# A change to a kernel

A Trainium2 kernel in raw Bass. Each change is traced through the code before it is run; then its result is given, and at the end why.

## The inputs

From the reference program:

~~~python
D_MODEL = 1024
BATCH = 1
SEQ = 256
DEPTH = 2
CHUNK = 64
N_MIXERS = 2
ROPE_THETA = 500000.0
EPS = 1e-6
A_HEADS = 16
A_KV_HEADS = 4
A_HEAD_DIM = 64
A_ROT = A_HEAD_DIM // 4
IDX_HEADS = 8
IDX_DIM = 64
IDX_ROT = IDX_DIM // 4
IDX_TOPK_MAX = 256
IDX_WEIGHT_SCALE = (IDX_HEADS ** -0.5) * (IDX_DIM ** -0.5)
A_QBLK = CHUNK
A_IN = A_HEADS * A_HEAD_DIM + 2 * A_KV_HEADS * A_HEAD_DIM + IDX_HEADS * IDX_DIM + IDX_DIM + IDX_HEADS
B_HEADS = 16
B_NOPE = 64
B_ROPE = 32
B_V = 64
B_Q_LORA = 384
B_KV_LORA = 256
B_QBLK = 128
B_IN = B_Q_LORA + B_KV_LORA + B_ROPE
D_FF = 4 * D_MODEL
N_A = (DEPTH + 1) // 2
N_B = DEPTH // 2
N_META = 16
POOL_WINDOWS = (2, 4, 8, 16)
N_POOL_GROUPS = len(POOL_WINDOWS)
POOL_GROUP = D_MODEL // N_POOL_GROUPS
DIFF_HEAD_DIM = 64
DIFF_HEADS = D_MODEL // (2 * DIFF_HEAD_DIM)
D_FF_2 = 256 * ((8 * D_MODEL // 3 + 255) // 256)
Q_BLOCK = 128
N_POOL_LAYERS = (DEPTH + 1) // 2
N_ATTN_LAYERS = DEPTH // 2
_drawn_inputs = setup_inputs
def setup_inputs(seed=0):
    out = dict(first_inputs(seed))
    for name, value in second_inputs(seed + 1).items():
        if name != "x":
            out[name + "_2"] = value
    return out
def setup_inputs(seed=0):
    import zlib
    import numpy as np
    out = dict(_drawn_inputs(seed))
    spreads = {}
    factors = {'b_q_norm': 8.0,
     'b_kv_norm': 8.0,
     'ffn_norm_post_2': 3.556,
     'mix_norm_post_2': 2.851,
     'attn_lambda_q1_2': 5.519,
     'attn_lambda_k1_2': 5.336,
     'attn_lambda_q2_2': 7.352,
     'attn_subln_2': 5.179}
    for name, (base, spread) in spreads.items():
        noise = np.random.default_rng([zlib.crc32(name.encode()), seed]).standard_normal(out[name].shape)
        drawn = base * np.exp(spread * noise) if base else spread * noise
        out[name] = __import__('jax').numpy.asarray(drawn.astype(out[name].dtype))
    for name, factor in factors.items():
        out[name] = (out[name] * factor).astype(out[name].dtype)
    return out
~~~

## The kernel

This version passes the check below. Parts that the changes do not touch are left out, as marked.

~~~python
from contextlib import ExitStack
import math
import numpy as np
import concourse.bass as bass
from concourse import mybir
F32 = mybir.dt.float32
F32R = mybir.dt.float32r
I32 = mybir.dt.int32
ACT = mybir.ActivationFunctionType
ALU = mybir.AluOpType
AX = mybir.AxisListType
ds = bass.ds
P = 128
D = 1024
KD = D // P
SEQ = 256
META = 16
T2 = SEQ + META
# ... lines 19 to 22 left out
A_HEADS, A_KV, HD = 16, 4, 64
# ... lines 24 to 37 left out
WINDOWS = (2, 4, 8, 16)
DIFF_HEADS = 8
DIFF_SCALE = HD ** -0.5
LAMBDA_INIT = 0.8 - 0.6 * math.exp(-0.3 * 1)
# ... lines 42 to 44 left out
C_ID = 0
C_RA = C_ID + P
# ... lines 47 to 51 left out
C_ALL = C_CAUSAL + 2 * T2
VEC_A = [("attn_norm", 2 * KD), ("mlp_norm", 2 * KD), ("final_norm", KD),
         ("ffn_norm_pre_2", 4 * KD), ("ffn_norm_post_2", 4 * KD)]
VEC_B = [("mix_norm_pre_2", 2 * KD), ("mix_norm_post_2", 2 * KD), ("pool_b_2", KD), ("pool_scale_2", KD),
         ("b_q_norm", KQL), ("b_kv_norm", KKV), ("attn_subln_2", 1)]
GAIN = {}
_at = 0
for _name, _rows in VEC_A + VEC_B:
    GAIN[_name] = _at
    _at += _rows
N_VEC_A = sum(r for _, r in VEC_A)
N_VEC_B = sum(r for _, r in VEC_B)
# ... lines 64 to 105 left out
    def add(self, name, k=1):
        self.n[name] = self.n.get(name, 0) + k
        return self.n[name]
# ... lines 109 to 114 left out
def plan():
# ... lines 116 to 119 left out
    gemms = [
        Gemm("a_in", [KD * 256] * 2 + [KD * 136] + [KD * 256] * 6, 9, dmas=[1, 1, 3, 4, 4, 4, 4, 1, 1]),
# ... lines 122 to 133 left out
        g.before = dict(read)
# ... lines 135 to 141 left out
def two_blocks_kernel(nc, A, consts, window, out):
    G, SIZES, LANDED = plan()
    N_CHUNKS = len(SIZES)
    ctx = ExitStack()
    with ctx:
        def sb(name, shape, dt=F32):
            return ctx.enter_context(nc.sbuf_tensor(name, shape, dt))
        def sem(name):
            return ctx.enter_context(nc.semaphore(name))
# ... lines 151 to 161 left out
        X = place("x_state", [P, KD, T2])
        XH = place("xg_high", [P, KD, T2], F32R)
        XL = place("xg_low", [P, KD, T2], F32R)
        F = place("mixer_out", [P, KD, T2])
        cst = place("constants", [P, C_ALL])
        winv = place("window_inverse", [P, len(WINDOWS), T2])
        ones = place("ones", [P, P])
        gain = place("gains", [P, N_VEC_A + N_VEC_B])
# ... lines 170 to 172 left out
        var = place("variance", [P, T2])
# ... lines 174 to 179 left out
        lam = place("lambda_cols", [P, 8])
# ... lines 181 to 222 left out
        PAD = max(WINDOWS)
        hnP = alias("pool_in", [P, KD, PAD + T2])
        win = [alias(f"pool_sum{i}", [P, KD, PAD + T2]) for i in range(2)]
        dfP = alias("pool_diff", [P, KD, T2])
        sub[0] = region
        meta_rows = alias("meta_rows", [META, D])
        vec_rows = [alias("vector_rows_a", [N_VEC_A, P]), alias("vector_rows_b", [N_VEC_B, P])]
# ... lines 230 to 234 left out
        lrow = alias("lambda_rows", [P, 4, HD])
        lprod = alias("lambda_products", [P, 2, HD])
        xrows = F[:].rearrange("p k t -> p (k t)")[:, 0:2 * D].rearrange("p (i d) -> p i d", i=2)
        vF = F
        ident = cst[:, C_ID:C_ID + P]
        rotA, rotB = cst[:, C_RA:C_RA + P], cst[0:B_QK, C_RB:C_RB + B_QK]
        acc = [ctx.enter_context(nc.psum_tensor(f"acc{i}", [P, 2, 512], F32)) for i in range(2)]
        sp = [ctx.enter_context(nc.psum_tensor(f"spare{i}", [P, 2, 512], F32)) for i in range(2)]
        normps = sp[1][:, 1]
# ... lines 244 to 250 stand in the diff
            q_ready k_ready c_var c_guess fg_ready pool_ready post_ready y_ready y_turned y_rows out_done""".split()
        S = {n: sem(n) for n in names}
        block = ctx.enter_context(nc.Block())
        @block.sync
        def _(sp_):
            def load_chunk(c, src, it=None, per=0, parts=None):
                if c >= 2 or it is not None:
                    sp_.wait_ge(S["w_low"], at(c - 1, it, per))
# ... lines 259 to 263 left out
                else:
# ... lines 265 to 268 left out
                    for j, (col, n) in enumerate(parts):
# ... lines 270 to 301 left out
            c, qi0 = G["a_in"].c0, Q_COLS + 2 * KV_COLS
# ... lines 303 to 314 left out
            for j, (a, b) in enumerate(((0, 256), (256, 512), (512, 672))):
# ... lines 316 to 341 left out
        def _(pool):
            pool.memset(ones[:], 1.0).then_inc(S["ones_set"], 1)
# ... lines 344 to 348 left out
        def _(pe):
# ... lines 350 to 363 left out
            def sum_squares(T, groups):
                pe.wait_ge(S["sq_read"], n.add("sq_read", groups))
                pe.matmul(normps[:, 0:T], ones[:], sqsum[:, 0:T], start=True, stop=True)\
                    .then_inc(S["norm_sum"], 1)
            def wide(g, j, T0, T, ready=None, it=None, per=0, tiles=None):
# ... lines 369 to 371 left out
                for k in range(KD):
                    if ready is not None and ready[k] is not None:
                        pe.wait_ge(*ready[k])
                    for m in range(2):
# ... lines 376 to 379 left out
                        ins = three(acc[u % 2][0:rows_, m, 0:T], *w, XH[:, k, T0:T0 + T], XL[:, k, T0:T0 + T],
                                    k == 0, k == KD - 1)
                ins.then_inc(S["w_used"], 1)
            def xg_waits(groups):
                waits = [None] * KD
                for a, b in groups:
                    waits[a] = (S["xg_ready"], n.add("xg_ready"))
# ... lines 387 to 391 left out
            def turn_rope(g, j, rows_, tiles, rot):
                u = g.u0 + j
                pe.wait_ge(S["dve_evac"], g.r0 + j + 1)
                pe.matmul(sp[0][0:rows_, u % 2, 0:tiles * SEQ], rot, ta[u % 2][0:rows_, 0:tiles, 0:SEQ],
# ... lines 396 to 438 left out
            def turn_v(g, tiles, token_tiles, src=vF):
# ... lines 440 to 442 left out
                for t0, nt in token_tiles:
                    for first in range(0, tiles, 4):
                        if q >= 4:
                            pe.wait_ge(S["v_ready"], done + q - 3)
                        for m in range(first, min(first + 4, tiles)):
                            ins = pe.transpose(sp[(q // 2) % 2][0:nt, q % 2, (m - first) * P:(m - first + 1) * P],
                                               src[:, m, t0:t0 + nt], ident)
# ... lines 450 to 452 left out
            def attention(pieces, scores, prob_tiles, values, probs_by):
                s0, t0, r0, o0 = n.get("s_read"), n.get("pt_ready"), n.get("probs"), n.get("o_read")
                def make_scores(p):
                    if p >= 2:
                        pe.wait_ge(S["s_read"], s0 + p - 1)
                    for c, (q, k) in enumerate(scores(*pieces[p])):
                        ins = pe.matmul(sp[p % 2][:, c, 0:k.shape[1]], q, k, start=True, stop=True)
                    ins.then_inc(S["s_full"], 1)
                def turn_probs(p):
# ... lines 462 to 464 left out
                    for slot, (c, k0, nk) in enumerate(prob_tiles(pieces[p][0])):
                        ins = pe.transpose(acc[0][0:nk, p % 2, slot * P:(slot + 1) * P], Pr[p % 2][:, c, k0:k0 + nk],
                                           ident)
                    ins.then_inc(S["pt_full"], 1)
                def make_out(p):
# ... lines 470 to 473 left out
                    for slot, (c, k0, nk) in enumerate(tiles):
# ... lines 475 to 491 left out
                n.add("pt_ready", N)
                n.add("o_read", N)
            def turn_out(signal, value):
                pe.wait_ge(S[signal], value)
                for i in range(2):
                    for half in range(2):
                        for k in range(4):
                            ins = pe.transpose(sp[i][:, half, k * P:(k + 1) * P],
                                               O[:, i, (4 * half + k) * P:(4 * half + k + 1) * P], ident)
                        ins.then_inc(S["o_turned"], 1)
            pe.wait_ge(S["const_in"], 16)
            pe.wait_ge(S["x_in"], 32)
            for i in range(2):
                for halfk in range(2):
                    for k in range(4):
                        ins = pe.transpose(acc[i][:, halfk, k * P:(k + 1) * P],
                                           xrows[:, i, (4 * halfk + k) * P:(4 * halfk + k + 1) * P], ident)
                    ins.then_inc(S["xrow_turned"], 1)
            pe.wait_ge(S["vec_in"], 16 * (len(VEC_A) + len(VEC_B)))
            pe.wait_ge(S["meta_in"], 16)
            for j, rows_ in enumerate((N_VEC_A, N_VEC_B)):
                pe.transpose(sp[1][:, j, 0:rows_], vec_rows[j][:, :], ident[0:rows_, 0:rows_])
            for k in range(KD):
                ins = pe.transpose(sp[0][:, 0, k * META:(k + 1) * META], meta_rows[:, k * P:(k + 1) * P],
# ... lines 516 to 521 stand in the diff
            wide(g, 1, META, SEQ)
            turn_rope(g, 0, P, 2, rotA)
            def key_and_weights(c, k, m):
                a = k * 136 + m * P
                return cols(c, a, a + (P if m == 0 else IDX_HEADS)), (P if m == 0 else IDX_HEADS)
            wide(g, 2, META, SEQ, tiles=key_and_weights)
            turn_rope(g, 1, P, 2, rotA)
            for j in range(3, 7):
# ... lines 530 to 536 left out
            for i in range(2):
                ins = pe.transpose(sp[1][:, 0, i * IDX_HEADS:(i + 1) * IDX_HEADS],
                                   wiF[0:IDX_HEADS, i * P:(i + 1) * P], ident[0:IDX_HEADS, 0:IDX_HEADS])
# ... lines 540 to 542 left out
            for q in range(8):
# ... lines 544 to 548 left out
                for c in range(2):
                    r = slice(c * HD, (c + 1) * HD)
                    ins = pe.matmul(sp[q % 2][:, c, 0:(i + 1) * P], qiA[r, m, i * P:(i + 1) * P],
# ... lines 552 to 578 left out
            def latent_unit(g, j, last, tiles, k0, KK, rows_, it=None):
                u = g.u0 + j
                wait_unit(g, j)
                for t, (dst, weights) in enumerate(tiles(u)):
                    for k in range(KK):
                        ins = three(dst, *weights(k), XH[:, k0 + k, META:META + SEQ], XL[:, k0 + k, META:META + SEQ],
# ... lines 585 to 588 left out
            for group in ((0, 2), (2, 3)):
                n.add("xg_ready")
            pe.wait_ge(S["xg_ready"], n.get("xg_ready"))
# ... lines 592 to 610 left out
            pe.wait_ge(S["xg_ready"], n.add("xg_ready"))
# ... lines 612 to 634 left out
            turn_out("o_read", n.get("o_read"))
            g = G["b_out"]
            for j in range(4):
                wide(g, j, META, SEQ, oT_waits() if j == 0 else None)
            mlp(1)
            sum_squares(SEQ, KD)
            ffn(0, 0, T2)
            sum_squares(T2, 1)
# ... lines 643 to 651 stand in the diff
                        a = (2 * j + k) * 256 + m * P
                        ins = three(acc[u % 2][:, m, 0:T2], *cols(g.c0, a, a + P), XH[:, 2 * j + k, :],
                                    XL[:, 2 * j + k, :], k == 0, k == 1)
                ins.then_inc(S["w_used" if j == 3 else "part_full"], 1)
            sum_squares(T2, 4)
            ffn(1, 0, T2)
            ffn(2, 0, T2)
            g = G["qkv"]
# ... lines 660 to 679 left out
            for i in range(2):
                for halfk in range(2):
                    for k in range(4):
                        ins = pe.transpose(acc[i][:, halfk, k * P:(k + 1) * P],
                                           X[:, 4 * halfk + k, META + i * P:META + (i + 1) * P], ident)
# ... lines 685 to 697 left out
        def _(act):
            n = Counts()
            def link(ins):
                ins.then_inc(S["act_step"], 1)
                act.wait_ge(S["act_step"], n.add("act_step"))
            def split(c, it=None, per=0):
                if c >= N_CHUNKS:
                    return
                act.wait_ge(S[f"w_landed{c % 2}"], at(LANDED[c], it, 8 * per))
                if c >= 2:
                    act.wait_ge(S["w_used"], at(c - 1, it, per))
                act.activation(whi[c % 2][:, 0:SIZES[c]], raw[c % 2][:, 0:SIZES[c]], ACT.Copy).then_inc(S["w_high"], 1)
            def high_parts(a, b, gcol, T0, T, src):
                for k in range(a, b):
                    ins = act.activation(XH[:, k, T0:T0 + T], src[:, k, T0:T0 + T], ACT.Identity,
                                         scale=gain[:, gcol + k:gcol + k + 1])
                ins.then_inc(S["xg_high"], 1)
            def make_squares(a, b, T0, T, width, src):
                act.activation(squares[:, a:b, 0:T], src[:, a:b, T0:T0 + T], ACT.Square,
                               scale=width ** -0.5).then_inc(S["sq_made"], 1)
            def xg(gcol, T0, T, waits=(1, 1, 1, 1), high=True):
                for (a, b), k in zip(PAIRS, waits):
                    if k:
                        act.wait_ge(S["x_ready"], n.add("x_ready", k))
                    if high:
                        high_parts(a, b, gcol, T0, T, X)
                    make_squares(a, b, T0, T, D, X)
                n.add("squares")
# ... lines 726 to 730 left out
            def residual(g, gcol, then):
                for j in range(4):
# ... lines 733 to 735 left out
                    make_squares(2 * j, 2 * j + 2, META, SEQ, D, X)
                n.add("squares")
                act.wait_ge(S["w_used"], g.c0 + 4)
                for a, b in PAIRS:
                    high_parts(a, b, gcol, META, SEQ, X)
                split(then)
            def root(T):
                act.wait_ge(S["var_made"], n.add("var_made"))
                link(act.activation(guess[:, 0:T], var[:, 0:T], ACT.Ln))
                act.activation(guess[:, 0:T], guess[:, 0:T], ACT.Exp, scale=-0.5).then_inc(S["guess_made"], 1)
            def mlp(layer, gcol):
                g = G[f"mlp_up{layer}"]
                def unit(j, it=None):
# ... lines 749 to 757 left out
                    act.activation(dst.rearrange("p (k t) -> p k t", k=2), tb[par][:, :, 0:SEQ], ACT.Copy)\
# ... lines 759 to 774 left out
                def unit(j, it=None):
# ... lines 776 to 778 left out
                    act.wait_ge(S["sq_read"], at(sq0 + j - 1, it, 2))
                    act.wait_ge(S["dve_evac"], at(g.r0 + j + 1, it, 2))
                    if gcol is not None:
                        dst = XH[:, j, META:] if it is None else XH[:, ds(it * 2 + j, 1), META:]
                        src = X[:, j, META:] if it is None else X[:, ds(it * 2 + j, 1), META:]
                        sc = gain[:, gcol + j:gcol + j + 1] if it is None else gain[:, ds(it * 2 + gcol + j, 1)]
                        act.activation(dst, src, ACT.Identity, scale=sc).then_inc(S["xg_high"], 1)
                    par = (sq0 + j + 1) % 2
                    src = X[:, j:j + 1, META:] if it is None else X[:, ds(it * 2 + j, 1), META:]
                    act.activation(sq[par][:, 0:1, 0:SEQ], src, ACT.Square, scale=D ** -0.5).then_inc(S["sq_made"], 1)
# ... lines 789 to 796 left out
            def post_unit(g, j, dst, bank, gcols, T, sq0, it=None, per=0):
                sem_, value = unit_full(g, j)
                act.wait_ge(sem_, at(value, it, per))
                for m, (d, gc) in enumerate(zip(dst, gcols)):
                    act.activation(d, bank[:, m, 0:T], ACT.Identity, scale=gc)
                par = (sq0 + j + 1) % 2
                if sq0 + j + 1 > 2:
                    act.wait_ge(S["sq_read"], at(sq0 + j - 1, it, per))
                act.activation(sq[par][:, 0:len(dst), 0:T], bank[:, 0:len(dst), 0:T], ACT.Square,
                               scale=D ** -0.5).then_inc(S["act_evac"], 1)
            def ffn(i, T0, T, post):
                g = G[f"ffn_up{i}"]
                h0 = n.get("up_value")
                def pair(j, it=None, first=False, last=False):
# ... lines 811 to 821 left out
                    act.activation(dst.rearrange("p (k t) -> p k t", k=2), tb[1][:, :, 0:T], ACT.Copy)\
# ... lines 823 to 832 left out
                def unit(j, it=None):
                    if j < KD - 1:
                        split(g.c0 + j + 2, it, 2)
                    gcol = GAIN["ffn_norm_post_2"] + i * KD + j
                    dst = F[:, j, T0:T0 + T] if it is None else F[:, ds(it * 2 + j, 1), T0:T0 + T]
                    gc = gain[:, gcol:gcol + 1] if it is None else gain[:, ds(it * 2 + gcol, 1)]
# ... lines 839 to 846 left out
            def copy_v(dst):
                for q, (pieces, d) in enumerate(dst):
                    act.wait_ge(S["v_turned"], n.add("v_turned"))
                    act.activation(d, pieces, ACT.Copy).then_inc(S["v_ready"], 1)
            def attention(pieces, keys, slots, outs):
# ... lines 852 to 861 left out
                def turned(p):
# ... lines 863 to 865 left out
                    for k0, k1, rows_ in slots(pieces[p][0]):
                        ins = act.activation(PT[p % 2][0:rows_, k0:k1, :], acc[0][0:rows_, p % 2, k0 * P:k1 * P]
                                             .rearrange("p (k t) -> p k t", t=P), ACT.Copy)
# ... lines 869 to 880 left out
            def out_high(gcol=None):
                for i in range(2):
                    for half_ in range(2):
                        act.wait_ge(S["o_turned"], n.add("o_turned"))
                        dst = XH[:, 4 * half_:4 * half_ + 4, META + i * P:META + (i + 1) * P]
                        src = sp[i][:, half_, :].rearrange("p (k t) -> p k t", k=4)
                        if gcol is None:
                            ins = act.activation(dst, src, ACT.Copy)
# ... lines 889 to 895 stand in the diff
                    src = A[name]
                    dims = len(src.shape)
                    flat = src if dims == 1 else src.rearrange(" ".join("abcd"[:dims]) + " -> (" +
                                                               " ".join("abcd"[:dims]) + ")")
                    act.dma_start(rows_[a:a + k, :], flat.rearrange("(k p) -> k p", p=P)).then_inc(S["vec_in"], 16)
                    a += k
# ... lines 902 to 912 stand in the diff
                act.activation(hf[:], ang[r][:], ACT.Sin, scale=0.5).then_inc(S["half_ready"], 1)
# ... lines 914 to 922 stand in the diff
            for j in range(1, 9):
                split(g.c0 + j + 2)
            copy_v([(sp[0][:, i, 0:KV_COLS], vA[:, i, :]) for i in range(2)])
            for q in range(8):
                act.wait_ge(S["idx_full"], q + 1)
                if q >= 2:
                    act.wait_ge(S["idx_read"], q - 1)
                nk = (q // 4 + 1) * P
                act.activation(Sm[q % 2][:, :, 0:nk], sp[q % 2][:, :, 0:nk], ACT.Relu).then_inc(S["idx_relu"], 1)
# ... lines 932 to 934 left out
            residual(G["a_out"], GAIN["mlp_norm"], G["mlp_up0"].c0 + 1)
            mlp(0, GAIN["attn_norm"] + KD)
# ... lines 937 to 941 left out
            act.wait_ge(S["x_ready"], n.add("x_ready"))
            latent_xg([(0, 2), (2, 3)], GAIN["b_q_norm"], B_QL)
            latent_xg([(3, 5)], GAIN["b_kv_norm"] - KQL, B_KVL)
# ... lines 945 to 951 left out
            copy_v([(sp[i][:, h, :], vB[:, i, h * 512:(h + 1) * 512]) for i in range(2) for h in range(2)])
            attention(pieces, lambda i: (i + 1) * P, lambda i: [(0, 2 * (i + 1), P)], None)
            out_high()
            residual(G["b_out"], GAIN["mlp_norm"] + KD, G["mlp_up1"].c0 + 1)
            mlp(1, None)
            root(SEQ)
            PRE, POST = GAIN["ffn_norm_pre_2"], GAIN["ffn_norm_post_2"]
            xg(PRE, 0, T2)
            split(G["ffn_up0"].c0 + 1)
            ffn(0, 0, T2, POST)
# ... lines 962 to 970 stand in the diff
                sem_, value = unit_full(g, j)
                act.wait_ge(sem_, value)
                bank = acc[(g.u0 + j) % 2]
                for m in range(2):
                    k = 2 * j + m
                    ins = act.activation(ta[j % 2][:, m, :], bank[:, m, 0:T2], ACT.Identity,
                                         scale=gain[:, GAIN["pool_scale_2"] + k:GAIN["pool_scale_2"] + k + 1],
                                         bias=gain[:, GAIN["pool_b_2"] + k:GAIN["pool_b_2"] + k + 1])
                ins.then_inc(S["act_evac"], 1)
                act.wait_ge(S["act_evac"], g.r0 + j + 1)
                for m in range(2):
                    k = 2 * j + m
                    gc = GAIN["mix_norm_post_2"] + k
                    act.activation(F[:, k, :], ta[j % 2][:, m, :], ACT.Identity, scale=gain[:, gc:gc + 1])
                par = n.add("squares") % 2
                act.wait_ge(S["sq_read"], n.get("squares") - 2)
                act.activation(sq[par][:], ta[j % 2][:], ACT.Square, scale=D ** -0.5).then_inc(S["sq_made"], 1)
            root(T2)
            xg(PRE + KD, 0, T2)
            split(G["ffn_up1"].c0 + 1)
            ffn(1, 0, T2, POST + KD)
            xg(PRE + 2 * KD, 0, T2)
            split(G["ffn_up2"].c0 + 1)
            ffn(2, 0, T2, POST + 2 * KD)
            xg(GAIN["mix_norm_pre_2"] + KD, 0, T2)
# ... lines 996 to 1001 left out
            copy_v([(sp[i % 2][0:nt, h, :], vC[0:nt, i, h * 512:(h + 1) * 512])
                    for i, nt in enumerate((P, P, META)) for h in range(2)])
            pieces = [(i, h) for h in range(DIFF_HEADS) for i in range(2)]
            def squares_of_out(p, i, h):
# ... lines 1006 to 1008 left out
                act.activation(O[:, i, h * P:(h + 1) * P], acc[1][:, p % 2, 0:P], ACT.Copy)
# ... lines 1010 to 1014 left out
            link(act.activation(guC[:], vaC[:], ACT.Ln))
            act.activation(guC[:], guC[:], ACT.Exp, scale=-0.5).then_inc(S["c_guess"], 1)
            out_high(GAIN["attn_subln_2"])
            g = G["w_o"]
            sq0 = n.get("squares")
            for j in range(4):
                if j < 3:
                    split(g.c0 + j + 2)
                gc = GAIN["mix_norm_post_2"] + KD + 2 * j
                post_unit(g, j, [F[:, 2 * j + m, META:] for m in range(2)], acc[(g.u0 + j) % 2],
                          [gain[:, gc + m:gc + m + 1] for m in range(2)], SEQ, sq0)
            n.add("squares", 4)
            root(SEQ)
            xg(PRE + 3 * KD, META, SEQ)
            split(G["ffn_up3"].c0 + 1)
            ffn(3, META, SEQ, POST + 3 * KD)
            for q in range(4):
                act.wait_ge(S["y_turned"], q + 1)
                i, h = q // 2, q % 2
                act.activation(xrows[:, i, h * 512:(h + 1) * 512], acc[i][:, h, :], ACT.Copy).then_inc(S["y_rows"], 1)
        @block.vector
        def _(dve):
            n = Counts()
            def x_done():
                dve.wait_ge(S["x_ready"], n.get("x_ready"))
            def link(ins):
                ins.then_inc(S["dve_step"], 1)
                dve.wait_ge(S["dve_step"], n.add("dve_step"))
            def split(c, it=None, per=0):
                if c >= N_CHUNKS:
                    return
                dve.wait_ge(S["w_high"], at(c + 1, it, per))
                s = slice(0, SIZES[c])
                dve.tensor_tensor(wlo[c % 2][:, s], raw[c % 2][:, s], whi[c % 2][:, s].bitcast(F32), ALU.subtract)\
                    .then_inc(S["w_low"], 1)
# ... lines 1050 to 1052 left out
            def across(v, tiles):
                return v.unsqueeze(1).to_broadcast([v.shape[0], tiles, v.shape[1]])
            def add_squares(tiles, T, made="sq_made"):
# ... lines 1056 to 1058 left out
                dve.wait_ge(S["sq_read"], q - 1)
                for t in range(tiles):
                    ins = dve.tensor_tensor(sqsum[:, 0:T], sqsum[:, 0:T], sq[q % 2][:, t, 0:T], ALU.add)
                    if t < tiles - 1:
                        link(ins)
                ins.then_inc(S["sq_read"], 1)
            def fold_squares(groups, tiles, T, first=0):
                dve.wait_ge(S["sq_made"], n.add("sq_made", groups))
                while tiles > 2:
                    up_ = tiles // 2
                    a, b = (squares[:, first + o:first + o + up_, 0:T] for o in (0, tiles - up_))
                    link(dve.tensor_tensor(a, a, b, ALU.add))
                    tiles -= up_
                a, b = (squares[:, first + o, 0:T] for o in (0, 1))
                dve.tensor_tensor(sqsum[:, 0:T], a, b, ALU.add).then_inc(S["sq_read"], 1)
                n.add("squares")
            def clear_sum():
                link(dve.memset(sqsum[:], 0.0))
            def low_parts(a, b, gcol, T0, T, src=None):
                src = src or X
                dve.wait_ge(S["xg_high"], n.add("xg_high"))
                for k in range(a, b):
                    gc = gcol + k
                    ins = dve.scalar_tensor_tensor(XL[:, k, T0:T0 + T], src[:, k, T0:T0 + T], gain[:, gc:gc + 1],
                                                   XH[:, k, T0:T0 + T].bitcast(F32), ALU.mult, ALU.subtract)
                ins.then_inc(S["xg_ready"], 1)
            def xg(gcol, T0, T, then):
                for a, b in PAIRS:
                    low_parts(a, b, gcol, T0, T)
                squares_after(then, T)
# ... lines 1089 to 1091 left out
            def variance(T):
                dve.wait_ge(S["norm_sum"], n.add("norm_sum"))
                dve.tensor_scalar(var[:, 0:T], normps[:, 0:T], EPS, None, ALU.add).then_inc(S["var_made"], 1)
# ... lines 1095 to 1097 left out
            def newton(dst, g_, v, s):
                link(dve.scalar_tensor_tensor(s, g_, -0.5, v, ALU.mult, ALU.mult))
                link(dve.tensor_tensor(s, s, g_, ALU.mult))
                link(dve.scalar_tensor_tensor(dst, s, 1.5, g_, ALU.add, ALU.mult))
            def scaled(g, j, dst, rows_, tiles, r, T, it=None, per=0, signal="dve_evac"):
                unit_wait(g, j, it, per)
                return dve.tensor_tensor(dst, acc[(g.u0 + j) % 2][0:rows_, 0:tiles, 0:T],
                                         across(r[0:rows_, 0:T], tiles), ALU.mult)
# ... lines 1106 to 1133 left out
            def mlp(layer, gcol):
                g = G[f"mlp_up{layer}"]
                def unit(j, it=None):
                    par = j % 2
                    unit_wait(g, j, it, 2)
                    dve.scalar_tensor_tensor(ta[par][:, :, 0:SEQ], acc[(g.u0 + j) % 2][:, :, 0:SEQ], 0.0,
                                             across(rstd[:, 0:SEQ], 2), ALU.max, ALU.mult).then_inc(S["dve_evac"], 1)
# ... lines 1141 to 1147 left out
                    dve.tensor_tensor(pair(HL[:, where]), tb[par][:, :, 0:SEQ], pair(HH[:, where]).bitcast(F32),
                                      ALU.subtract).then_inc(S["hid_ready"], 1)
# ... lines 1150 to 1165 left out
                def down_unit(j, it=None):
# ... lines 1167 to 1173 left out
                    dve.tensor_tensor(tile(X), tile(X), acc[(g.u0 + j) % 2][:, 0:1, 0:SEQ], ALU.add)\
                        .then_inc(S["dve_evac"], 1)
                    if gcol is not None:
                        dve.wait_ge(S["xg_high"], at(xh0 + j + 1, it, 2))
                        sc = gain[:, gcol + j:gcol + j + 1] if it is None else gain[:, ds(it * 2 + gcol + j, 1)]
                        dve.scalar_tensor_tensor(tile(XL), tile(X), sc, tile(XH).bitcast(F32), ALU.mult, ALU.subtract)\
                            .then_inc(S["xg_ready"], 1)
                    dve.wait_ge(S["sq_made"], at(sm0 + j + 1, it, 2))
                    dve.wait_ge(S["sq_read"], at(sq0 + j, it, 2))
                    dve.tensor_tensor(sqsum[:, 0:SEQ], sqsum[:, 0:SEQ], sq[(sq0 + j + 1) % 2][:, 0, 0:SEQ], ALU.add)\
                        .then_inc(S["sq_read"], 1)
# ... lines 1185 to 1193 left out
                n.add("sq_made", KD)
                if gcol is not None:
                    n.add("xg_high", KD)
            def post_norm(T0, T, signal="x_ready", gcol=None):
                for q in range(4):
                    t = ta[q % 2][:, :, 0:T]
                    link(dve.tensor_tensor(t, F[:, 2 * q:2 * q + 2, T0:T0 + T], across(rstd[:, 0:T], 2), ALU.mult))
                    x = X[:, 2 * q:2 * q + 2, T0:T0 + T]
# ... lines 1202 to 1205 left out
                if gcol is not None:
                    x_done()
                    low_parts(KD - 2, KD, gcol, T0, T)
            def ffn(i, T0, T, signal="x_ready", gcol=None):
                g = G[f"ffn_up{i}"]
                def pair(j, it=None, first=False, last=False):
                    z, e, q, a = (v[:, :, 0:T] for v in (ta[0], tb[0], ta[1], tb[1]))
                    if first:
                        variance(T)
# ... lines 1215 to 1217 left out
                    dve.tensor_tensor(z, acc[(g.u0 + j) % 2][:, :, 0:T], across(rstd[:, 0:T], 2), ALU.mult)\
# ... lines 1219 to 1222 left out
                    dve.tensor_tensor(q, e, across(rstd[:, 0:T], 2), ALU.mult).then_inc(S["dve_step"], 1)
                    dve.wait_ge(S["dve_step"], at(st0 + j // 2 + 1, it, 1))
                    unit_wait(g, j + 1, it, 2)
                    dve.tensor_tensor(a, acc[(g.u0 + j + 1) % 2][:, :, 0:T], q, ALU.mult).then_inc(S["dve_evac"], 1)
# ... lines 1227 to 1230 left out
                    where = slice(h, h + 2 * T) if it is None else ds(it * 2 * T + h, 2 * T)
                    two = lambda v: v.rearrange("p (k t) -> p k t", k=2)
                    dve.tensor_tensor(two(HL[:, where]), a, two(HH[:, where]).bitcast(F32), ALU.subtract)\
# ... lines 1234 to 1248 left out
                def unit(j, it=None):
# ... lines 1250 to 1252 left out
                    dve.wait_ge(S["sq_read"], at(sq0 + j, it, 2))
                    dve.tensor_tensor(sqsum[:, 0:T], sqsum[:, 0:T], sq[(sq0 + j + 1) % 2][:, 0, 0:T], ALU.add)\
                        .then_inc(S["sq_read"], 1)
# ... lines 1256 to 1262 left out
                variance(T)
                refine(rstd, T)
                post_norm(T0, T, signal, gcol)
            def attention(pieces, scale, keys, mask, outs, combine=None):
                s0, e0, o0 = n.get("s_full"), n.get("exp_done"), n.get("o_full")
                def scores(p):
# ... lines 1269 to 1274 left out
                    link(dve.scalar_tensor_tensor(s, sp[p % 2][:, :, 0:nk], scale, across(mask(i), 2), ALU.mult,
                                                  ALU.add))
                    dve.tensor_reduce(rowneg[:, p % 4], s, AX.X, ALU.max, negate=True).then_inc(S["s_read"], 1)
# ... lines 1278 to 1288 left out
            def outs_of(heads):
                def outs(p, i, m, o0):
                    link(dve.reciprocal(rowinv[:, p % 4], rowsum[:, p % 4]))
# ... lines 1292 to 1294 left out
                    dve.tensor_tensor(dst, src, rowinv[:, p % 4].unsqueeze(2).to_broadcast([P, 2, HD]), ALU.mult)\
                        .then_inc(S["o_read"], 1)
                return outs
            def out_low(gcol=None):
                for i in range(2):
                    for half_ in range(2):
                        dve.wait_ge(S["oT_high"], n.add("oT_high"))
                        dst = (slice(None), slice(4 * half_, 4 * half_ + 4), slice(META + i * P, META + (i + 1) * P))
                        src = sp[i][:, half_, :].rearrange("p (k t) -> p k t", k=4)
                        if gcol is None:
                            ins = dve.tensor_tensor(XL[dst], src, XH[dst].bitcast(F32), ALU.subtract)
                        else:
# ... lines 1307 to 1330 stand in the diff
                link(dve.tensor_scalar(t[:], ang[r][:], 1 / (2 * math.pi), ROUND, ALU.mult, ALU.add))
                link(dve.tensor_scalar(t[:], t[:], ROUND, None, ALU.subtract))
                for part in TURN_PARTS:
# ... lines 1334 to 1354 stand in the diff
                    [(qA[:, 2 * j:2 * j + 2], 2) for j in range(4)] + [(kA[:], 2)]
            for j in range(9):
                if j == 8:
                    scaled(g, 8, vF[:, 0:2, 0:SEQ], P, 2, rstd, SEQ).then_inc(S["dve_evac"], 1)
                elif j == 2:
                    unit_wait(g, 2)
                    dve.scalar_tensor_tensor(wiF[0:IDX_HEADS, :], acc[(g.u0 + 2) % 2][0:IDX_HEADS, 1, 0:SEQ],
                                             IDX_SCALE, rstd[0:IDX_HEADS, 0:SEQ], ALU.mult, ALU.mult)\
# ... lines 1363 to 1370 left out
            for q in range(8):
                i, m = q // 4, q % 4
                nk = (i + 1) * P
                if q == 0:
                    dve.wait_ge(S["wi_turned"], 1)
                    dve.tensor_copy(wiA[:], sp[1][:, 0, 0:2 * IDX_HEADS].rearrange("p (i h) -> p i h", i=2))\
# ... lines 1377 to 1379 left out
                for c in range(2):
                    add_to = cst[:, C_CHUNK + i * SEQ:C_CHUNK + i * SEQ + nk] if m == 0 and c == 0 else \
                        score[:, i, 0:nk]
                    ins = dve.scalar_tensor_tensor(score[:, i, 0:nk], Sm[q % 2][:, c, 0:nk],
                                                   wiA[:, i, 2 * m + c:2 * m + c + 1], add_to, ALU.mult, ALU.add)
                    if c == 0:
                        link(ins)
                ins.then_inc(S["idx_read"], 1)
                dve.wait_ge(S["idx_read"], q + 1)
            for i in range(2):
                s = score[:, i, 0:(i + 1) * P]
                for _ in range(TOPK // 8):
                    link(dve.max(top8[:], s))
                    link(dve.match_replace(s, top8[:], s, TAKEN))
                link(dve.tensor_scalar(hide[:, i, 0:(i + 1) * P], s, TAKEN / 2, NEG, ALU.is_gt, ALU.mult))
# ... lines 1395 to 1402 left out
            residual(G["a_out"], GAIN["mlp_norm"], G["mlp_up0"].c0 + 1)
            mlp(0, GAIN["attn_norm"] + KD)
            g = G["b_in"]
            variance(SEQ)
# ... lines 1407 to 1413 left out
            dve.tensor_tensor(F[:, 4, 0:SEQ], acc[u % 2][:, 0, 0:SEQ], rstd[:, 0:SEQ], ALU.mult)\
                .then_inc(S["x_ready"], 1)
            n.add("x_ready")
            dve.tensor_tensor(ta[u % 2][0:B_QK, 0, 0:SEQ], acc[u % 2][0:B_QK, 1, 0:SEQ], rstd[0:B_QK, 0:SEQ],
                              ALU.mult).then_inc(S["dve_evac"], 1)
            latents = Flat(F, META)
            low_parts(0, 2, GAIN["b_q_norm"], META, SEQ, latents)
            low_parts(2, 3, GAIN["b_q_norm"], META, SEQ, latents)
            fold_squares(2, KQL, SEQ)
            low_parts(3, 5, GAIN["b_kv_norm"] - KQL, META, SEQ, latents)
            rope(u, B_QK, 1, cosB, sinB, kB[0:B_QK, 0:1, :], "kr_ready")
            variance(SEQ)
# ... lines 1426 to 1428 left out
            for j in range(8):
# ... lines 1430 to 1432 left out
                if j == 1:
                    variance(SEQ)
# ... lines 1435 to 1440 left out
            for j in range(8):
                if j % 2 == 0:
# ... lines 1443 to 1445 left out
                    dve.tensor_tensor(kB[0:B_NOPE, h:h + 4, :], bank, across(rstd2[0:B_NOPE, 0:SEQ], 4), ALU.mult)\
# ... lines 1447 to 1451 left out
            attention(pieces, B_SCALE, lambda i: (i + 1) * P,
                      lambda i: cst[:, C_CHUNK + i * SEQ:C_CHUNK + i * SEQ + (i + 1) * P], outs_of(beside))
            out_low()
            residual(G["b_out"], GAIN["mlp_norm"] + KD, G["mlp_up1"].c0 + 1)
            mlp(1, None)
            variance(SEQ)
            refine(rstd, SEQ)
            def normed(dst, gcol, T0, T, k):
                return dve.scalar_tensor_tensor(dst, X[:, k, T0:T0 + T], gain[:, gcol + k:gcol + k + 1], rstd[:, 0:T],
                                                ALU.mult, ALU.mult)
            for k in range(KD):
                ins = normed(X[:, k, META:], GAIN["final_norm"], META, SEQ, k)
                if k % 2:
                    ins.then_inc(S["x_ready"], 1)
                    n.add("x_ready")
            PRE = GAIN["ffn_norm_pre_2"]
            x_done()
            xg(PRE, 0, T2, G["ffn_up0"].c0 + 1)
            ffn(0, 0, T2)
# ... lines 1471 to 1498 stand in the diff
            variance(T2)
            refine(rstd, T2)
            post_norm(0, T2, gcol=PRE + KD)
            squares_after(G["ffn_up1"].c0 + 1, T2)
            ffn(1, 0, T2, gcol=PRE + 2 * KD)
            squares_after(G["ffn_up2"].c0 + 1, T2)
            ffn(2, 0, T2, gcol=GAIN["mix_norm_pre_2"] + KD)
            g = G["qkv"]
            squares_after(g.c0 + 1, T2)
            variance(T2)
            split(g.c0 + 2)
            refine(rstd, T2)
            for j in range(12):
# ... lines 1512 to 1519 left out
                dve.tensor_tensor(dst, src, across(r, 2), ALU.mult).then_inc(S["dve_evac"], 1)
# ... lines 1521 to 1523 left out
            def difference(p, e0):
# ... lines 1525 to 1527 left out
                link(dve.reciprocal(rowinv[:, p % 4], rowsum[:, p % 4]))
                link(dve.tensor_tensor(rowinv[:, p % 4, 1:2], rowinv[:, p % 4, 1:2], lam[:, 5:6], ALU.mult))
                a, b = Pr[p % 2][:, 0, 0:nk], Pr[p % 2][:, 1, 0:nk]
                link(dve.tensor_scalar(b, b, rowinv[:, p % 4, 1:2], None, ALU.mult))
                dve.scalar_tensor_tensor(a, a, rowinv[:, p % 4, 0:1], b, ALU.mult, ALU.add)\
                    .then_inc(S["probs_ready"], 1)
            attention(pieces, DIFF_SCALE, lambda i: (i + 1) * P + META,
                      lambda i: cst[:, C_CAUSAL + i * T2:C_CAUSAL + i * T2 + (i + 1) * P + META], None, difference)
# ... lines 1536 to 1539 left out
            for i in range(2):
                o = O[:, i, :].rearrange("p (h d) -> p h d", d=P)
                ins = dve.tensor_tensor(o, o, rsC[:, i].unsqueeze(2).to_broadcast([P, DIFF_HEADS, P]), ALU.mult)
            ins.then_inc(S["o_all"], 1)
            out_low(GAIN["attn_subln_2"])
# ... lines 1545 to 1551 left out
            variance(SEQ)
# ... lines 1553 to 1556 left out
_INS = ['x', 'positions', 'attn_norm', 'mlp_norm', 'a_w_in', 'a_w_out', 'b_w_in', 'b_q_norm', 'b_kv_norm',
        'b_w_q_up', 'b_w_kv_up', 'b_w_out', 'mlp_w_up', 'mlp_w_down', 'final_norm', 'meta_tokens_2',
        'ffn_norm_pre_2', 'ffn_norm_post_2', 'ffn_w1_2', 'ffn_w3_2', 'ffn_w2_2', 'mix_norm_pre_2',
        'mix_norm_post_2', 'pool_w_2', 'pool_b_2', 'pool_scale_2', 'attn_w_qkv_2', 'attn_w_o_2',
        'attn_lambda_q1_2', 'attn_lambda_k1_2', 'attn_lambda_q2_2', 'attn_lambda_k2_2', 'attn_subln_2']
# ... lines 1562 to 1580 left out
~~~

## The check

Each version is built for the chip and then run in the instruction-level simulator with its race detector on. The run must end, and the outputs must be finite and agree with the reference within bounds. A version can fail by a data race, a semaphore race, a deadlock, NaN or inf, wrong values, a read of memory that it has not written, or a refusal by the build. The simulator fills memory that was never written with NaN and refuses most reads of bytes that still belong to an earlier tile.

## Change 1, to the kernel above

~~~diff
--- before.py
+++ after.py
@@ -244,7 +244,7 @@
         rstd2 = place("rstd_second", [P, T2])
         names = """x_in meta_in vec_in const_in window_in pos_in lambda_in
             w_landed0 w_landed1 w_high w_low w_used dve_evac act_evac part_full
-            ones_set xrow_turned vec_turned x_ready xg_high xg_ready sq_made sq_read norm_sum var_made
+            ones_set gain_ready xrow_turned vec_turned x_ready xg_high xg_ready sq_made sq_read norm_sum var_made
             guess_made dve_step act_step hid_high hid_ready gate_silu rope_turned kr_ready kr_spread
             angle_ready half_ready lam_ready lam_exp v_turned v_ready wi_in wi_turned wi_ready idx_full idx_relu idx_read
             s_full s_read exp_done probs_ready pt_full pt_ready o_full o_read o_all o_turned oT_high oT_ready
@@ -516,6 +516,7 @@
                                    ident[0:META, 0:META])
             ins.then_inc(S["vec_turned"], 1)
             g = G["a_in"]
+            pe.wait_ge(S["const_in"], 32)
             pe.wait_ge(S["ones_set"], 1)
             wide(g, 0, META, SEQ, xg_waits(PAIRS))
             sum_squares(SEQ, 1)
@@ -643,9 +644,9 @@
             g = G["pool"]
             begin(g)
             pe.wait_ge(S["w_low"], g.c0 + 1)
-            pe.wait_ge(S["xg_ready"], n.add("xg_ready"))
             for j in range(4):
                 u = g.u0 + j
+                pe.wait_ge(S["xg_ready"], n.add("xg_ready"))
                 wait_unit(g, j)
                 for m in range(2):
                     for k in range(2):
@@ -889,7 +890,7 @@
                         else:
                             ins = act.activation(dst, src, ACT.Identity, scale=gain[:, gcol:gcol + 1])
                         ins.then_inc(S["oT_high"], 1)
-            act.dma_start(cst[:], consts).then_inc(S["const_in"], 16)
+            act.dma_start(ident, consts[:, C_ID:C_ID + P]).then_inc(S["const_in"], 16)
             for rows_, table in zip(vec_rows, (VEC_A, VEC_B)):
                 a = 0
                 for name, k in table:
@@ -902,11 +903,16 @@
             act.dma_start(meta_rows[:], A["meta_tokens_2"]).then_inc(S["meta_in"], 16)
             act.dma_start(posi[:], A["positions"].rearrange("a t -> (a t)").partition_broadcast(P))\
                 .then_inc(S["pos_in"], 16)
+            act.dma_start(cst[:, C_RA:], consts[:, C_RA:]).then_inc(S["const_in"], 16)
             for j, name in enumerate(("q1", "k1", "q2", "k2")):
                 act.dma_start(lrow[:, j], A[f"attn_lambda_{name}_2"].rearrange("a d -> (a d)").partition_broadcast(P))\
                     .then_inc(S["lambda_in"], 16)
             act.dma_start(winv[:].rearrange("p w t -> p (w t)"), window.rearrange("w t -> (w t)")
                           .partition_broadcast(P)).then_inc(S["window_in"], 16)
+            split(0)
+            act.wait_ge(S["gain_ready"], 2)
+            xg(GAIN["attn_norm"], META, SEQ, (4, 0, 0, 0))
+            split(1)
             for r, (sn, hf) in enumerate(((sinA, half[0]), (sinB, half[1]))):
                 act.wait_ge(S["angle_ready"], r + 1)
                 act.activation(sn[:], ang[r][:], ACT.Sin)
@@ -914,9 +920,6 @@
             act.preload_act_table_set("natural_log_exp_and_others")
             act.wait_ge(S["lam_ready"], 1)
             act.activation(lam[:, 2:4], lam[:, 0:2], ACT.Exp).then_inc(S["lam_exp"], 1)
-            split(0)
-            xg(GAIN["attn_norm"], META, SEQ, (4, 0, 0, 0))
-            split(1)
             g = G["a_in"]
             split(2)
             root(SEQ)
@@ -962,9 +965,10 @@
             xg(None, 0, T2, high=False)
             split(G["ffn_up1"].c0)
             root(T2)
-            act.wait_ge(S["pool_ready"], 1)
-            act.activation(XH[:].rearrange("p k t -> p (k t)"), dfP[:].rearrange("p k t -> p (k t)"), ACT.Copy)\
-                .then_inc(S["xg_high"], 1)
+            for j in range(4):
+                act.wait_ge(S["pool_ready"], j + 1)
+                act.activation(XH[:, 2 * j:2 * j + 2, :], dfP[:, 2 * j:2 * j + 2, :], ACT.Copy)\
+                    .then_inc(S["xg_high"], 1)
             g = G["pool"]
             sq0 = n.get("squares")
             for j in range(4):
@@ -1307,24 +1311,23 @@
                             ins = dve.scalar_tensor_tensor(XL[dst], src, gain[:, gcol:gcol + 1], XH[dst].bitcast(F32),
                                                            ALU.mult, ALU.subtract)
                         ins.then_inc(S["oT_ready"], 1)
-            dve.wait_ge(S["vec_turned"], 1)
-            for j, (a, k) in enumerate(((0, N_VEC_A), (N_VEC_A, N_VEC_B))):
-                link(dve.tensor_copy(gain[:, a:a + k], sp[1][:, j, 0:k]))
-            dve.tensor_copy(X[:, :, 0:META], sp[0][:, 0, 0:KD * META].rearrange("p (k t) -> p k t", k=KD))
             for i in range(2):
                 for h in range(2):
                     dve.wait_ge(S["xrow_turned"], 2 * i + h + 1)
                     dve.tensor_copy(X[:, 4 * h:4 * h + 4, META + i * P:META + (i + 1) * P],
                                     acc[i][:, h, :].rearrange("p (k t) -> p k t", k=4)).then_inc(S["x_ready"], 1)
                     n.add("x_ready")
-            post = GAIN["ffn_norm_post_2"]
-            link(dve.tensor_scalar(gain[:, post:post + 4 * KD], gain[:, post:post + 4 * KD], 0.5, None, ALU.mult))
-            pb, ps_, sub_ = GAIN["pool_b_2"], GAIN["pool_scale_2"], GAIN["attn_subln_2"]
-            link(dve.tensor_tensor(gain[:, pb:pb + KD], gain[:, pb:pb + KD], gain[:, ps_:ps_ + KD], ALU.mult))
-            link(dve.tensor_scalar(gain[:, sub_:sub_ + 1], gain[:, sub_:sub_ + 1], 1.0 - LAMBDA_INIT, None, ALU.mult))
+            dve.wait_ge(S["vec_turned"], 1)
+            for j, (a, k) in enumerate(((0, N_VEC_A), (N_VEC_A, N_VEC_B))):
+                dve.tensor_copy(gain[:, a:a + k], sp[1][:, j, 0:k]).then_inc(S["gain_ready"], 1)
+            dve.tensor_copy(X[:, :, 0:META], sp[0][:, 0, 0:KD * META].rearrange("p (k t) -> p k t", k=KD))
+            split(0)
+            x_done()
+            dve.wait_ge(S["gain_ready"], 2)
+            xg(GAIN["attn_norm"], META, SEQ, 1)
             dve.wait_ge(S["pos_in"], 16)
             link(dve.tensor_copy(posf[:], posi[:]))
-            dve.wait_ge(S["const_in"], 16)
+            dve.wait_ge(S["const_in"], 32)
             for r, col in enumerate((C_INVA, C_INVB)):
                 t = turns[r]
                 link(dve.tensor_scalar(ang[r][:], posf[:], cst[:, col:col + 1], None, ALU.mult))
@@ -1334,21 +1337,24 @@
                     link(dve.scalar_tensor_tensor(ang[r][:], t[:], -part, ang[r][:], ALU.mult, ALU.add))
                 dve.tensor_scalar(ang[r][:], ang[r][:], 3.1415925, -3.1415925, ALU.min, ALU.max)\
                     .then_inc(S["angle_ready"], 1)
+            dve.wait_ge(S["lambda_in"], 64)
+            for q in range(2):
+                link(dve.tensor_tensor(lprod[:, q], lrow[:, 2 * q], lrow[:, 2 * q + 1], ALU.mult))
+            dve.tensor_reduce(lam[:, 0:2], lprod[:], AX.X, ALU.add).then_inc(S["lam_ready"], 1)
+            post = GAIN["ffn_norm_post_2"]
+            link(dve.tensor_scalar(gain[:, post:post + 4 * KD], gain[:, post:post + 4 * KD], 0.5, None, ALU.mult))
+            pb, ps_, sub_ = GAIN["pool_b_2"], GAIN["pool_scale_2"], GAIN["attn_subln_2"]
+            link(dve.tensor_tensor(gain[:, pb:pb + KD], gain[:, pb:pb + KD], gain[:, ps_:ps_ + KD], ALU.mult))
+            link(dve.tensor_scalar(gain[:, sub_:sub_ + 1], gain[:, sub_:sub_ + 1], 1.0 - LAMBDA_INIT, None, ALU.mult))
+            g = G["a_in"]
+            variance(SEQ)
             for r, (hf, cs) in enumerate(((half[0], cosA), (half[1], cosB))):
                 dve.wait_ge(S["half_ready"], r + 1)
                 link(dve.scalar_tensor_tensor(cs[:], hf[:], -2.0, hf[:], ALU.mult, ALU.mult))
                 link(dve.tensor_scalar(cs[:], cs[:], 1.0, None, ALU.add))
-            dve.wait_ge(S["lambda_in"], 64)
-            for q in range(2):
-                link(dve.tensor_tensor(lprod[:, q], lrow[:, 2 * q], lrow[:, 2 * q + 1], ALU.mult))
-            dve.tensor_reduce(lam[:, 0:2], lprod[:], AX.X, ALU.add).then_inc(S["lam_ready"], 1)
             dve.wait_ge(S["lam_exp"], 1)
             link(dve.tensor_tensor(lam[:, 4:5], lam[:, 3:4], lam[:, 2:3], ALU.subtract))
             link(dve.tensor_scalar(lam[:, 5:6], lam[:, 4:5], LAMBDA_INIT, None, ALU.subtract))
-            split(0)
-            xg(GAIN["attn_norm"], META, SEQ, 1)
-            g = G["a_in"]
-            variance(SEQ)
             split(g.c0 + 2)
             refine(rstd, SEQ)
             kinds = [(qiA[:, 0:2], 2), (qiA[:, 2:4], 2), (kiA[:].unsqueeze(1), 1)] + \
@@ -1471,28 +1477,32 @@
             for buf in (hnP, win[0], win[1]):
                 link(dve.memset(buf[:, :, 0:PAD], 0.0))
             fold_squares(4, KD, T2)
+            variance(T2)
             split(G["ffn_up1"].c0)
-            variance(T2)
             refine(rstd, T2)
             for k in range(KD):
                 ins = normed(hnP[:, k, PAD:], GAIN["mix_norm_pre_2"], 0, T2, k)
             link(ins)
             dve.wait_ge(S["window_in"], 16)
+            def pool_low(j):
+                dve.wait_ge(S["xg_high"], n.add("xg_high"))
+                t = (slice(None), slice(2 * j, 2 * j + 2))
+                dve.tensor_tensor(XL[t], dfP[t], XH[t].bitcast(F32), ALU.subtract).then_inc(S["xg_ready"], 1)
             src = hnP
             for lvl, w in enumerate(WINDOWS):
                 dst = win[lvl % 2]
                 link(dve.tensor_tensor(dst[:, 2 * lvl:, PAD:], src[:, 2 * lvl:, PAD:],
                                        src[:, 2 * lvl:, PAD - w // 2:PAD - w // 2 + T2], ALU.add))
+                s, x = (v[:, 2 * lvl:2 * lvl + 2, PAD:] for v in (dst, hnP))
                 d = dfP[:, 2 * lvl:2 * lvl + 2, :]
-                link(dve.tensor_tensor(d, dst[:, 2 * lvl:2 * lvl + 2, PAD:], across(winv[:, lvl], 2), ALU.mult))
-                ins = dve.tensor_tensor(d, d, hnP[:, 2 * lvl:2 * lvl + 2, PAD:], ALU.subtract)
+                dve.scalar_tensor_tensor(d[:, :, w:], s[:, :, w:], 1 / w, x[:, :, w:], ALU.mult, ALU.subtract)
+                link(dve.tensor_tensor(d[:, :, 0:w], s[:, :, 0:w], across(winv[:, lvl, 0:w], 2), ALU.mult))
+                dve.tensor_tensor(d[:, :, 0:w], d[:, :, 0:w], x[:, :, 0:w], ALU.subtract).then_inc(S["pool_ready"], 1)
+                if lvl:
+                    pool_low(lvl - 1)
                 src = dst
-            ins.then_inc(S["pool_ready"], 1)
-            dve.wait_ge(S["pool_ready"], 1)
-            dve.wait_ge(S["xg_high"], n.add("xg_high"))
-            flat = lambda v: v.rearrange("p k t -> p (k t)")
-            dve.tensor_tensor(flat(XL[:]), flat(dfP[:]), flat(XH[:]).bitcast(F32), ALU.subtract)\
-                .then_inc(S["xg_ready"], 1)
+            dve.wait_ge(S["pool_ready"], 4)
+            pool_low(3)
             clear_sum()
             for j in range(4):
                 add_squares(2, T2)
~~~

### Trace

1. The hunks in order.
 - Names: new semaphore `gain_ready`.
 - PE start: `wait_ge(const_in, 32)` before `wide(g, 0, ...)`.
 - PE pool: the `xg_ready` wait moves into the loop over `j` (XH, XL, acc).
 - ACT DMA: `cst` is loaded as `ident` (columns 0 to 127, `const_in` +16) and, later, `cst[:, C_RA:]` (`const_in` +16).
 - ACT start: `split(0)`, a wait on `gain_ready` 2, `xg` and `split(1)` move ahead of the Sin work.
 - ACT pool: four copies from dfP to XH behind `pool_ready` 1 to 4, each giving `xg_high`.
 - DVE start: the X copies come before the gain copies; `split(0)` and `xg` come before the angles; `const_in` is awaited at 32; the lambda products and gain scaling come later; `variance` comes before the cosines.
 - DVE pool: `variance` before `split`, a split of each difference at column w, and four `pool_low` steps.

2. `gain_ready`. DVE issues two `tensor_copy(gain[:, a:a + k], sp[1][:, j, 0:k]).then_inc(S["gain_ready"], 1)`, giving values 1 and 2. ACT waits for 2 before `high_parts` reads gain, and DVE waits for 2 before its own `xg`. Only DVE increments it, in order, so value 2 means both copies. This closes.

3. Does moving the gain scaling after `xg` race with ACT? `high_parts` reads the `attn_norm` columns, 0 to 7. The scaling writes the `ffn_norm_post_2`, `pool_b_2` and `attn_subln_2` columns. These are disjoint, and they are used only much later, behind DVE signals. This closes.

4. Does `sp[1]` hold? The transposes of `vec_rows` fill `sp[1][:, 0]` and `sp[1][:, 1]`; `normps` is `sp[1][:, 1]`. The norm matmul waits on `sq_read`, which DVE raises in `fold_squares`, behind its wait on `gain_ready` 2. The gain copies are therefore complete before the bank is overwritten.

5. Can the new start deadlock?
 - ACT: `split(0)` needs a landed chunk. `xg` needs `gain_ready` 2 and `x_ready` 4.
 - DVE raises `x_ready` 1 to 4 from the four `xrow_turned` values, then the gains, then `split(0)` from `w_high` 1.
 - DVE's `xg` takes `xg_high` from ACT, and the following squares and split take ACT's `split(1)`.
 - DVE then gives `angle_ready` 1 and 2 and `lam_ready`. It waits in `variance(SEQ)` for PE's `norm_sum`.
 - PE needs `const_in` 32, `ones_set`, weight chunk 0 and XL, all supplied earlier.
 - ACT gives `half_ready` and `lam_exp` without needing the variance, and only then reaches `root`. No cycle appears in the printed lines.

6. The constants DMA. ACT issues `act.dma_start(ident, consts[:, C_ID:C_ID + P]).then_inc(S["const_in"], 16)`. The vector rows, `meta_rows` and `posi` follow, then `act.dma_start(cst[:, C_RA:], consts[:, C_RA:]).then_inc(S["const_in"], 16)`. No `act.wait_ge` stands between them, so both transfers can be in flight. The columns are disjoint (0 to 127 and 128 onward), so the two writes do not meet.
 The full waits are for 32: PE before `wide`, and DVE before the angles. At 32 both transfers have landed. Those two close.

7. Does every consumer wait for 32? PE's first block still reads `pe.wait_ge(S["const_in"], 16)`, followed by `pe.wait_ge(S["x_in"], 32)` and sixteen transposes with `ident`. Before the change one DMA fed `const_in`, so 16 meant that it had landed. Now the total is 32, and 16 can be reached in several ways:
 - the ident DMA gives 16 and the rest gives 0: ident is whole;
 - the ident DMA gives 10 and the rest gives 6: ident is partial, and the wait passes;
 - the ident DMA gives 8 and the rest gives 8: ident is partial, and the wait passes.
 The Trainium skill's page "DMA: Bandwidth & Descriptors" says that completion is not FIFO per issuing engine, that each of up to 16 engines posts its own +1, and that two DMAs in flight sharing a semaphore can fill each other's count. Issue order on ACT does not close this.

8. Could another wait order the second transfer behind PE's wait? The second DMA would have to be issued after something that PE signals following its `const_in` 16 wait. ACT's printed DMA sequence has no wait, so it does not depend on PE. `x_in` covers the x rows only. The later waits `vec_in` and `meta_in` name other semaphores and stand after the first sixteen transposes. Nothing closes it. Other grouped loads are awaited at their totals: `x_in` at 32, `vec_in` at 16 times the table length, `lambda_in` at 64. The intermediate value on `const_in` is the new pattern.

9. Pool arithmetic. For w = 2, d columns 2 to 271 take s / 2 − x, and columns 0 and 1 take s times `winv`, then minus x. For w = 16 the split is at 16. Beyond column w the window is full, so 1/w matches an average over w. The `link` stands between the multiply and the in-place subtract. Values hold.

10. Pool counts. `pool_ready` rises to 1, 2, 3, 4, and ACT waits j + 1. `pool_low(0)` runs after level 1's subtract, `pool_low(1)` after level 2's and `pool_low(2)` after level 3's; `pool_low(3)` runs after the wait for 4. Each takes one `xg_high` and gives one `xg_ready`, and PE takes one per `j` and reads tiles 2j and 2j + 1. Four against four matches.

11. Window buffers: level 2 writes `win[0][:, 4:]`. The level 0 difference read `win[0][:, 0:2]`, and level 1's add, which read `win[0][:, 2:]`, was linked. No overlap is harmed. ACT may now write ta, F and sq for unit 0 while DVE still reads dfP; whether they share bytes depends on the left-out `alias` placement, as does any overlap of the early squares with the angle or row buffers. No printed line shows a fault there.

12. The riskiest place is the wait of step 7. It is met at the beginning of PE's stream, ahead of all pool work. The values may well come out right in a run where ident lands first, but a detector that follows increments sees a wait for 16 that either of two unordered DMA increments can meet. The fault would also read as unordered access to `ident`, though the ambiguous semaphore is its source. The forecast is a semaphore race on `const_in`.

Verdict before the run: it fails with a semaphore race (chance of passing: 7 in 100).

### Result

The version failed with a semaphore race.

~~~text
SemaphoreRace: Activation (I-6989) increments semaphore 103:const_in from 16 to 32 and is not ordered after PE (I-611)'s wait for it >= 16, which can be met by Activation (I-6974) (incremented it to 16) and also by this update: on hardware the wait may pass after either.
~~~

## Trying a fix

Step 7 found it: Activation I-6974 is the `ident` load, I-6989 the `cst[:, C_RA:]` load, and I-611 PE's wait for `const_in` 16. A separate semaphore for the second load removes the ambiguity while both stay in flight; the other printed grouped waits use totals.

~~~diff
--- before.py
+++ after.py
@@ -245,5 +245,5 @@
         names = """x_in meta_in vec_in const_in window_in pos_in lambda_in
             w_landed0 w_landed1 w_high w_low w_used dve_evac act_evac part_full
-            ones_set gain_ready xrow_turned vec_turned x_ready xg_high xg_ready sq_made sq_read norm_sum var_made
+            ones_set gain_ready table_in xrow_turned vec_turned x_ready xg_high xg_ready sq_made sq_read norm_sum var_made
             guess_made dve_step act_step hid_high hid_ready gate_silu rope_turned kr_ready kr_spread
             angle_ready half_ready lam_ready lam_exp v_turned v_ready wi_in wi_turned wi_ready idx_full idx_relu idx_read
@@ -517,5 +517,5 @@
             ins.then_inc(S["vec_turned"], 1)
             g = G["a_in"]
-            pe.wait_ge(S["const_in"], 32)
+            pe.wait_ge(S["table_in"], 16)
             pe.wait_ge(S["ones_set"], 1)
             wide(g, 0, META, SEQ, xg_waits(PAIRS))
@@ -904,5 +904,5 @@
             act.dma_start(posi[:], A["positions"].rearrange("a t -> (a t)").partition_broadcast(P))\
                 .then_inc(S["pos_in"], 16)
-            act.dma_start(cst[:, C_RA:], consts[:, C_RA:]).then_inc(S["const_in"], 16)
+            act.dma_start(cst[:, C_RA:], consts[:, C_RA:]).then_inc(S["table_in"], 16)
             for j, name in enumerate(("q1", "k1", "q2", "k2")):
                 act.dma_start(lrow[:, j], A[f"attn_lambda_{name}_2"].rearrange("a d -> (a d)").partition_broadcast(P))\
@@ -1328,5 +1328,5 @@
             dve.wait_ge(S["pos_in"], 16)
             link(dve.tensor_copy(posf[:], posi[:]))
-            dve.wait_ge(S["const_in"], 32)
+            dve.wait_ge(S["table_in"], 16)
             for r, col in enumerate((C_INVA, C_INVB)):
                 t = turns[r]
~~~

Now `const_in` ends at 16 and means only that `ident` landed. `table_in` ends at 16 and covers the rotations, angle columns and masks, which PE and DVE read after their waits. No printed wait for `const_in` 32 remains, and neither load waits for an engine, so no deadlock is added. One more semaphore is a small cost. The remaining risk is a hidden fault in left-out buffer placement, for the earlier squares or pool work. Chance of passing: 87 in 100.

The patched version passed the check.

The diff leaves one load on `const_in` and one on `table_in`, so a wait on either names one transfer, and the pass bears out that the shared count was the fault. This cures the fault: both DMAs can still be in flight, and the early start and four-part pool work stay at the cost of one semaphore. The four edits ran together, so none is proven alone, and the patched version was not run on a chip. The printed lines show no other place to mend. The loads behind `x_in` are left out, so step 8 and the try only assume that its wait for 32 is a total.

## Why change 1 failed

A wait for a count is safe from an increment it did not count, but that could also meet it in place of one it counted, only when that increment is ordered after the wait or after the increments it counted; the second load's was ordered after neither. Before the change one DMA fed the semaphore, so 16 could mean only that load. A run on a chip could go wrong as well: PE could read an `ident` that has not fully landed.

The trace in hindsight. The forecast of the failing run was right. Step 7 decided it, with step 6 showing the two unwaited DMAs and step 8 ruling out another ordering. Step 1 leaves one move vague: the lambda products now come later than `xg`, which moved up past them, but ahead of the cosine loop, behind which they stood before; step 5 uses that order. Steps 4 and 5 lean on the left-out body of `squares_after`. Step 9 leans on the unseen contents of `winv`, and step 11 leaves the `alias` placement open. The patched version keeps the early `xg`, the moved `variance` and the four-part pool work, so its pass settles those doubts for the simulator.

To carry over. When one load is split into two DMAs on the same semaphore, recheck every wait on it: a wait below the new total no longer says which transfer landed, even if both come from one queue in order, unless the later load's increment is ordered after that wait or after the increments that the wait counted.
